# A change to a kernel

A Trainium2 kernel in Tile. Each change is traced through the code before it is run; then its result is given, and at the end why.

## The inputs

From the reference program:

~~~python
D_MODEL = 1024
BATCH = 1
SEQ = 512
DEPTH = 2
HEAD_DIM = 64
ROPE_THETA = 500000.0
ROT_DIMS = HEAD_DIM // 4
NORM_EPS = 1e-6
D_FF = 2816
Q_BLOCK = 128
MASK_BIG = 1e30
NSA_HEADS = 8
NSA_KV_GROUPS = 2
NSA_HPG = NSA_HEADS // NSA_KV_GROUPS
CMP_LEN = 32
CMP_STRIDE = 16
CMP_HIDDEN = 2 * HEAD_DIM
SEL_LEN = 64
SEL_TOPN = 16
SEL_LOCAL = 2
WIN_LEN = 512
DIL_HEADS = 8
DIL_PAIRS = ((128, 1), (512, 4), (2048, 16))
MLA_HEADS = 16
MLA_Q_RANK = 256
MLA_KV_RANK = 128
MLA_NOPE = 64
MLA_ROPE = 32
MLA_V = 64
NSA_Q_W = NSA_HEADS * HEAD_DIM
NSA_KV_W = NSA_KV_GROUPS * HEAD_DIM
NSA_GATE_W = 3 * NSA_HEADS
DIL_W = DIL_HEADS * HEAD_DIM
EVEN_IN_SPLITS = (NSA_Q_W,) + (NSA_KV_W,) * 6 + (NSA_GATE_W,) + (DIL_W,) * 3
EVEN_IN_W = sum(EVEN_IN_SPLITS)
EVEN_OUT_W = NSA_Q_W + DIL_W
MLA_IN_W = MLA_Q_RANK + MLA_KV_RANK + MLA_ROPE
N_EVEN = (DEPTH + 1) // 2
N_ODD = DEPTH // 2
CTX_LEN = 256
GRID_W = 64
N_MIXERS = 3
MIXER_POOL = 0
MIXER_ATTN = 1
MIXER_RET = 2
ATTN_HEADS = 8
def setup_inputs(seed=0):
    out = dict(first_inputs(seed))
    for name, value in second_inputs(seed + 1).items():
        if name != "x":
            out[name + "_2"] = value
    return out
def setup_inputs(seed=0):
    import zlib
    import numpy as np
    out = dict(_drawn_inputs(seed))
    spreads = {}
    factors = {'ffn1_norm': 4.299,
     'ffn2_norm': 4.75,
     'mix_norm': 6.912,
     'nsa_cmp_pos_k': 8.0,
     'nsa_cmp_pos_v': 2.686,
     'mla_q_norm': 8.0,
     'mla_kv_norm': 8.0,
     'final_norm': 2.759,
     'ctx_2': 5.181,
     'ada_b_2': 3.743,
     'pool_b_2': 8.0,
     'pool_scale_2': 3.966,
     'attn_q_gain_2': 8.0,
     'attn_k_gain_2': 8.0,
     'ffn_conv_b_2': 32.722}
    for name, (base, spread) in spreads.items():
        noise = np.random.default_rng([zlib.crc32(name.encode()), seed]).standard_normal(out[name].shape)
        drawn = base * np.exp(spread * noise) if base else spread * noise
        out[name] = jnp.asarray(drawn.astype(out[name].dtype))
    for name, factor in factors.items():
        out[name] = (out[name] * factor).astype(out[name].dtype)
    return out
~~~

## The kernel

This version passes the check below. Parts that the changes do not touch are left out, as marked.

~~~python
import math
from contextlib import ExitStack, contextmanager
import numpy as np
import concourse.bacc as bacc
import concourse.bass as bass
import concourse.tile as tile
from concourse import mybir
from concourse.bass_utils import run_bass_kernel_spmd
F32 = mybir.dt.float32
F32R = mybir.dt.float32r
BF = mybir.dt.bfloat16
I32 = mybir.dt.int32
AF = mybir.ActivationFunctionType
OP = mybir.AluOpType
AX = mybir.AxisListType
PSUM = bass.MemoryType.PSUM
D, S, C, FF = 1024, 512, 256, 2816
KD = D // 128
KF = FF // 128
NB = S // 128
EPS = 1e-6
# ... lines 22 to 31 left out
EV_W = tuple(sum(n for _, n in g) for g in EV_GROUPS)
def _rope_np(theta, pos, dims):
    inv = (np.float32(theta) ** (-np.arange(0, dims, 2, dtype=np.float32) / np.float32(dims))).astype(np.float32)
    ang = pos.astype(np.float32)[:, None] * inv[None, :]
    return np.cos(ang).astype(np.float32), np.sin(ang).astype(np.float32)
def _by_block(t):
    return np.ascontiguousarray(t.reshape(NB, 128, -1).transpose(1, 0, 2))
def constants():
# ... lines 40 to 42 left out
    c["ident"] = np.eye(128, dtype=f)
    c["causal"] = np.where(p[None, :] <= p[:, None], 0.0, NEG).astype(f)
    d = p[:, None] + 384 - np.arange(512)[None, :]
    cnt = ((d >= 0) & (d <= 128)).astype(int) + ((d >= 0) & (d % 4 == 0)) + ((d >= 0) & (d % 16 == 0))
    c["dil"] = np.where(cnt > 0, np.log(np.maximum(cnt, 1)) * 8.0, NEG).astype(f)
    t = np.arange(S)
    n = np.arange(32)
    ok = (16 * n[None, :] + 31 <= t[:, None]) & (n[None, :] < 31)
    c["cmpneg"] = _by_block(np.where(ok, 0.0, NEG).astype(f))
    c["cmpone"] = _by_block(ok.astype(f))
    co, si = _rope_np(500000.0, t, 16)
    c["ropep"] = _by_block(np.concatenate([co, co, -si, si], 1))
    co, si = _rope_np(500000.0, t, 32)
    c["ropem"] = _by_block(np.concatenate([co, co, -si, si], 1))
# ... lines 57 to 62 stand in the diff
            if e < w // 2:
                edge[g, 0, e] = w / (e + w // 2)
            u = 8 - e
            if u < w // 2:
                edge[g, 1, e] = w / (u + w // 2)
    c["edge"] = np.ascontiguousarray(np.broadcast_to(edge.reshape(1, 64), (128, 64)))
    return c
def _cols(v):
    return np.asarray(v).reshape(-1, 128).T
COLS = {}
def _pack_cols(a):
    parts, at = [], 0
    for name, v in a:
# ... lines 76 to 78 left out
        parts.append(m)
    return np.ascontiguousarray(np.concatenate(parts, 1))
def _ktiles(w):
    return w.reshape(w.shape[0] // 128, 128, w.shape[1])
def _up(wa, wb):
    k, n = wa.shape
    a = wa.reshape(KD, 128, n // 128, 128).transpose(2, 1, 0, 3)
    b = wb.reshape(KD, 128, n // 128, 128).transpose(2, 1, 0, 3)
    return np.ascontiguousarray(np.stack([a, b], 2)).reshape(n // 128, 128, 2048)
def _pairs(w, k0, k1):
    n = w.shape[1]
    t = w[k0 * 128:k1 * 128].reshape(k1 - k0, 128, n // 256, 2, 128).transpose(2, 1, 3, 0, 4)
    return np.ascontiguousarray(t).reshape(n // 256, 128, 2 * (k1 - k0) * 128)
def _down(w):
    out = np.zeros((12, 128, 2048), w.dtype)
    for i, (k0, k1) in enumerate(PARTS):
        out[4 * i:4 * i + 4, :, :2 * (k1 - k0) * 128] = _pairs(w, k0, k1)
    return out
def _rows(w, cuts):
    out = []
    for at, n in cuts:
        t = _ktiles(w)[:, :, at:at + n]
        out.append(t)
    t = np.concatenate(out, 2)
    k, _, n = t.shape
    h = k // 2
    return np.ascontiguousarray(t.reshape(2, h, 128, n).transpose(0, 2, 1, 3)).reshape(2, 128, h * n)
def pack(i):
# ... lines 107 to 109 left out
    o["xT"] = np.ascontiguousarray(i["x"][0].T.reshape(KD, 128, S).transpose(1, 0, 2))
    o["ctxT"] = np.ascontiguousarray(i["ctx_2"][0].T.reshape(KD, 128, C).transpose(1, 0, 2))
    up, dn = [], []
    for l in range(2):
        for b in (1, 2):
            up.append(_up(i[f"ffn{b}_w_gate"][l], i[f"ffn{b}_w_up"][l]))
            dn.append(_down(i[f"ffn{b}_w_down"][l]))
    for l in range(2):
        w = i["ffn_w_up_2"][l]
        up.append(_up(w[:, :FF], w[:, FF:]))
        dn.append(_down(i["ffn_w_down_2"][l]))
    o["up"] = np.stack(up)
    o["down"] = np.stack(dn)
    ev = np.zeros((12, 128, 2048), f)
    for g, cuts in enumerate(EV_GROUPS):
# ... lines 125 to 128 left out
    for n in "kv":
        o["cw1" + n] = np.ascontiguousarray(
            i[f"nsa_cmp_{n}_w1"][0].reshape(16, 128, 128).transpose(1, 0, 2)).reshape(128, 2048)
    w2k = i["nsa_cmp_k_w2"][0]
    o["cw2"] = np.ascontiguousarray(np.concatenate([w2k, w2k, i["nsa_cmp_v_w2"][0]], 1))
    o["mlain"] = _rows(i["mla_w_in"][0], ((0, 416),))
    wq = i["mla_w_uq"][0].reshape(2, 128, 4, 4, 96)
    wq = np.concatenate([wq[..., :64].reshape(2, 128, 4, 256), wq[..., 64:].reshape(2, 128, 4, 128)], 3)
    o["wuq"] = np.ascontiguousarray(wq.transpose(2, 1, 0, 3)).reshape(4, 128, 768)
    wk = i["mla_w_ukv"][0].reshape(128, 4, 4, 128)
    wk = np.concatenate([wk[..., :64].reshape(128, 4, 256), wk[..., 64:].reshape(128, 4, 256)], 2)
    o["wukv"] = np.ascontiguousarray(wk).reshape(128, 2048)
    o["mlaout"] = _pairs(i["mla_w_out"][0], 0, 8)
    wqkv = i["attn_w_qkv_2"][0]
# ... lines 143 to 149 stand in the diff
    cols = [("f1", i["ffn1_norm"]), ("f2", i["ffn2_norm"]), ("mix", i["mix_norm"]), ("fin", i["final_norm"]),
            ("nw", i["norm_w_2"]), ("pb", i["pool_b_2"]), ("psc", i["pool_scale_2"]), ("ab", i["ada_b_2"]),
            ("mq", i["mla_q_norm"]), ("mkv", i["mla_kv_norm"]),
            ("cw", i["ffn_conv_w_2"]), ("cb", i["ffn_conv_b_2"]), ("c", i["c_2"]), ("cc", i["c_ctx_2"]),
            ("posk", pk.T), ("posv", pv.T)]
    o["cols"] = _pack_cols(cols)
    o["gains"] = np.ascontiguousarray(np.concatenate([i["attn_q_gain_2"], i["attn_k_gain_2"]], 0).reshape(1, 256))
    return o
class Net:
    def __init__(self, tc, aps, ctx):
        self.tc, self.nc, self.a, self.ctx = tc, tc.nc, aps, ctx
        nc = self.nc
# ... lines 162 to 168 stand in the diff
            nc.sync.dma_start(t, aps["xT"][:, k])
            self.x.append(t)
        self.cols = self.cst.tile([128, aps["cols"].shape[1]], F32, name="cols")
        nc.scalar.dma_start(self.cols, aps["cols"])
        self.ident = self.cst.tile([128, 128], F32, name="ident")
        nc.scalar.dma_start(self.ident, aps["ident"])
        self.identr = self.cst.tile([128, 128], F32R, name="identr")
        nc.vector.tensor_copy(self.identr, self.ident)
        self.identb = self.cst.tile([128, 128], BF, name="identb")
        nc.vector.tensor_copy(self.identb, self.ident)
        causal = self.act.tile([128, 128], F32, name="causal", tag="dg", bufs=2)
# ... lines 180 to 182 left out
        self.ones = self.cst.tile([128, 128], F32, name="ones")
        nc.vector.memset(self.ones, 1.0)
        self.mean = self.cst.tile([128, 1], F32, name="mean")
        nc.vector.memset(self.mean, 1.0 / D)
    def col(self, name, i, n=1):
        at, w = COLS[name]
        assert i + n <= w
        return self.cols[:, at + i:at + i + n]
    @contextmanager
    def phase(self, name, **banks):
        with self.psum(name, **banks):
            with self.sbuf(name) as tp:
                yield tp
    @contextmanager
    def psum(self, name, **banks):
        with self.tc.tile_pool(name=name + "_ps", bufs=1, space=PSUM, reuse_waits="tile") as ps:
            self.ps, self.banks = ps, banks
            yield ps
    @contextmanager
    def sbuf(self, name):
        with self.tc.tile_pool(name=name + "_sb", bufs=1, reuse_waits="tile") as tp:
            self.tp = tp
            yield tp
    def bank(self, tag, name=None, dt=F32, n=512):
        return self.ps.tile([128, n], dt, name=name or tag, tag=tag, bufs=self.banks[tag])
    def tmp(self, tag, bufs, n=512, dt=F32, shape=None, name=None):
        return self.tp.tile(shape or [128, n], dt, name=name or tag, tag=tag, bufs=bufs)
    def raw(self, src, n=2048):
        t = self.wp.tile([128, 2048], F32, name="raw", tag="raw", bufs=2)
        self.nc.sync.dma_start(t[:, :n], src)
        return t
    def unit(self, src, n=2048, chunk=1024):
        nc = self.nc
        raw = self.raw(src, n)
        out = []
        for at in range(0, n, chunk):
            m = min(chunk, n - at)
            h = self.wp.tile([128, 1024], F32R, name="whi", tag="whi", bufs=3)
            l = self.wp.tile([128, 1024], F32R, name="wlo", tag="wlo", bufs=3)
            nc.scalar.copy(h[:, :m], raw[:, at:at + m])
            nc.vector.tensor_tensor(l[:, :m], raw[:, at:at + m], h[:, :m], op=OP.subtract)
            out.append((h, l))
        return out, chunk
    @staticmethod
    def blk(u, at, n=128):
        u, chunk = u
        h, l = u[at // chunk]
        at %= chunk
        assert at + n <= chunk
        return h[:, at:at + n], l[:, at:at + n]
    def mm3(self, ps, w, x, start, stop):
        mm = self.nc.tensor.matmul
        mm(ps, w[0], x[0], start=start, stop=False)
        mm(ps, w[0], x[1], start=False, stop=False)
        mm(ps, w[1], x[0], start=False, stop=stop)
    def split(self, h, l, src, scale=None):
# ... lines 239 to 245 left out
    def rsqrt(self, y, v, tmp):
        nc = self.nc
        nc.vector.tensor_scalar(tmp.bitcast(I32), v.bitcast(I32), 1, None, op0=OP.logical_shift_right)
        nc.vector.tensor_scalar(y.bitcast(I32), tmp.bitcast(I32), -1.0, float(0x5F3759DF), op0=OP.mult, op1=OP.add)
        for _ in range(3):
            nc.vector.tensor_tensor(tmp, y, y, op=OP.mult)
            nc.vector.scalar_tensor_tensor(tmp, tmp, -0.5, v, op0=OP.mult, op1=OP.mult)
            nc.vector.scalar_tensor_tensor(y, tmp, 1.5, y, op0=OP.add, op1=OP.mult)
    def pair(self, k):
        h = self.act.tile([128, S], F32R, name="xh", tag=f"xh{k}")
        l = self.act.tile([128, S], F32R, name="xl", tag=f"xl{k}")
        return h, l
    def squares(self, ss, k, src, scale=1.0):
        nc = self.nc
        if k == 0:
            nc.scalar.activation(ss, src, AF.Square, scale=scale)
        else:
            q = self.act.tile([128, S], F32, name="sq", tag="sq", bufs=2)
            n = src.shape[1]
            nc.scalar.activation(q[:, :n], src, AF.Square, scale=scale)
            nc.vector.tensor_tensor(ss, ss, q[:, :n], op=OP.add)
    def newss(self, n=S):
        t = self.act.tile([128, S], F32, name="ss", tag="ss", bufs=2)
        return t[:, :n]
    def scaled(self, g):
        xs, ss = [None] * KD, []
        def split(k):
            xs[k] = self.pair(k)
            self.split(*xs[k], self.x[k], g(k))
        def sq(k):
            if not ss:
                ss.append(self.newss())
            self.squares(ss[0], k, self.x[k])
        return (xs, ss), split, sq
    def meansq(self, ss, tag="ps", rows=D):
        nc = self.nc
        n = ss.shape[1] // 128
        ps = self.bank(tag, "pr")
        for b in range(n):
            nc.tensor.matmul(ps[:, b:b + 1], ss[:, b * 128:b * 128 + 128], self.mean, start=True, stop=True)
        v = self.act.tile([128, 16], F32, name="rv", tag="rv", bufs=4)
        return ps[:, 0:n], v, n
    def rnorm(self, ss, tag="ps"):
        nc = self.nc
        ps, v, n = self.meansq(ss, tag)
# ... lines 291 to 296 stand in the diff
        ps = self.bank(tag, "pR")
        for b in range(n):
            dg = self.act.tile([128, 128], F32, name="dg", tag="dg", bufs=2)
            nc.vector.tensor_scalar(dg, self.ident, r[:, b:b + 1], None, op0=OP.mult)
            nc.tensor.matmul(ps[:, b * 128:b * 128 + 128], self.ones, dg, start=True, stop=True)
        R = self.tmp(name, 1)
        nc.scalar.copy(R[:, :n * 128], ps[:, :n * 128])
        return R[:, :n * 128]
    def swiglu(self, f, op, after):
        nc = self.nc
        xs, ss = op
        with self.phase(f"ffn{f}", ps=8):
            R = None
            wait = []
            def evac(j, pg, pu):
                gt = self.tmp("gt", 3)
                nc.vector.tensor_tensor(gt, pg, R, op=OP.mult)
                nc.scalar.activation(gt, gt, AF.Silu)
                ut = self.tmp("ut", 3)
                nc.vector.tensor_tensor(ut, pu, R, op=OP.mult)
# ... lines 317 to 320 left out
                al.append((h, l))
            for i, (k0, k1) in enumerate(PARTS):
                al = []
                for j in range(k0, k1):
                    u = self.unit(self.a["up"][f, j])
                    pg, pu = self.bank("ps", "pg"), self.bank("ps", "pu")
                    for k in range(KD):
                        self.mm3(pg, self.blk(u, k * 128), xs[k], k == 0, k == KD - 1)
                    for k in range(KD):
                        self.mm3(pu, self.blk(u, 1024 + k * 128), xs[k], k == 0, k == KD - 1)
                    if j == 0:
                        r = self.rnorm(ss[0])
                        wait = [(j, pg, pu)]
                        continue
                    if j == 1:
                        R = self.spread(r)
# ... lines 337 to 340 left out
                for m2 in range(4):
                    u = self.unit(self.a["down"][f, 4 * i + m2, :, :2 * n * 128], 2 * n * 128)
                    for mm in range(2):
                        m = 2 * m2 + mm
                        ps = self.bank("ps", "pd")
                        for k in range(n):
                            self.mm3(ps, self.blk(u, (mm * n + k) * 128), al[k], k == 0, k == n - 1)
                        nc.vector.scalar_tensor_tensor(self.x[m], ps, 0.5, self.x[m], op0=OP.mult, op1=OP.add)
                        if i == 2:
# ... lines 350 to 358 stand in the diff
            u = self.unit(src[m2])
            for mm in range(2):
                m = 2 * m2 + mm
                ps = self.bank("s", "pd")
                for k in range(KD):
                    self.mm3(ps, self.blk(u, (mm * KD + k) * 128), moving[k], k == 0, k == KD - 1)
                g = 1.0 if gate is None else gate(m)
                nc.vector.scalar_tensor_tensor(self.x[m], ps, g, self.x[m], op0=OP.mult, op1=OP.add)
                for fn in after:
                    fn(m)
        for fn in late:
            for m in range(KD):
                fn(m)
    def rope(self, view, half, tab):
        nc = self.nc
        h = view.shape[1]
        w = 2 * half
# ... lines 376 to 380 left out
        nc.vector.tensor_tensor(u[:, :, 0:half], view[:, :, half:w], tb(w, w + half), op=OP.mult)
        nc.vector.tensor_tensor(u[:, :, half:w], view[:, :, 0:half], tb(w + half, 2 * w), op=OP.mult)
        nc.vector.tensor_tensor(view, t, u, op=OP.add)
    def project(self, units, n, xs, evac, nb=NB, tag="s"):
        ps = {}
        for half in range(2):
            u = self.unit(units[half], 4 * n, 2 * n)
            for b in range(nb):
                if half == 0:
                    ps[b] = self.bank(tag, "pj")
                for kk in range(4):
                    k = 4 * half + kk
                    x = xs[k]
                    xb = (x[0][:, b * 128:b * 128 + 128], x[1][:, b * 128:b * 128 + 128])
                    w = self.blk(u, kk * n, n)
                    self.mm3(ps[b][:, :n], xb, w, k == 0, k == KD - 1)
                if half == 1:
                    evac(b, ps[b])
    def units_attention(self, units, scale, skew=3):
# ... lines 400 to 461 left out
    def even(self, op, after, late):
        nc = self.nc
        a = self.a
        xs, ss = op
        SC = 0.125
        self.o = [None] * KD
        with self.phase("ev", s=4, t=2, o=2) as keep:
# ... lines 469 to 482 left out
            with self.sbuf("ev_a") as tp:
                r = None
                g0, g1 = {}, {}
# ... lines 486 to 698 left out
    def mla(self, op, after, late):
        nc = self.nc
        a = self.a
        xs, ss = op
        self.o = [None] * KD
        scale = 96.0 ** -0.5
        with self.phase("ml", s=4, t=2, o=2) as keep:
# ... lines 706 to 737 left out
            with self.sbuf("ml_b") as tp:
                tok, V, job = {}, {}, {}
# ... lines 740 to 764 left out
                def prep(p):
# ... lines 766 to 769 left out
                    for b in range(NB):
                        for w in range(2):
                            ps = self.bank("t", "tr", F32R)
# ... lines 773 to 777 left out
                            nc.scalar.copy(big[:, w, :, :, b * 128:b * 128 + 128],
                                           ps[0:96].rearrange("p (l h t) -> p l h t", l=2, h=2))
                    job[p] = big
                def qk(p, hh):
                    def fn(s, i, n):
                        big = job[p]
                        qb = slice(i * 128, i * 128 + 128)
                        mm = nc.tensor.matmul
                        mm(s[:, :n], big[:, 0, 0, hh, qb], big[:, 1, 0, hh, :n], start=True, stop=False)
                        mm(s[:, :n], big[:, 0, 1, hh, qb], big[:, 1, 0, hh, :n], start=False, stop=False)
                        mm(s[:, :n], big[:, 0, 0, hh, qb], big[:, 1, 1, hh, :n], start=False, stop=False)
                        mm(s[:, qb], self.identb, self.maskb, start=False, stop=True)
                    return fn
                units = []
                for p in range(8):
                    for i in range(NB):
                        for hh in range(2):
                            h4 = 2 * (p % 2) + hh
                            units.append(dict(
# ... lines 797 to 802 left out
                self.units_attention(units, scale)
            self.residual(a["mlaout"], self.o, after, late)
    def silu_small(self, dst, src):
        nc = self.nc
        nc.scalar.activation(dst, src, AF.Silu)
    def ada_setup(self, pool):
        nc = self.nc
        self.sc = [self.cst.tile([128, KD], F32, name=f"silu{i}") for i in range(2)]
# ... lines 811 to 824 stand in the diff
                    if k == 0:
# ... lines 826 to 839 stand in the diff
        nc = self.nc
        t = self.cst.tile([128, KD], F32, name=name)
        nc.vector.scalar_tensor_tensor(t, self.mod[i][:, 8 * j:8 * j + 8], 1.0, self.col("nw", l * KD, KD),
                                       op0=OP.add, op1=OP.mult)
        if extra is not None:
            nc.vector.tensor_tensor(t, t, extra, op=OP.mult)
        return lambda k: t[:, k:k + 1]
# ... lines 847 to 853 stand in the diff
        nc.vector.tensor_tensor(dst[1], xr, dst[0], op=OP.subtract)
    def cpair(self, k):
        return [self.cp.tile([128, C], F32R, name=f"c{n}", tag=f"c{n}{k}") for n in "hl"]
    def pool_operand(self, k, x, R, A, sh, dst):
# ... lines 858 to 873 stand in the diff
            at = (2 * g + e) * 8
            nc.vector.tensor_tensor(s[:, lo:lo + 8], s[:, lo:lo + 8], self.edge[:, at:at + 8], op=OP.mult)
        nc.vector.scalar_tensor_tensor(s[:, :n], s[:, :n], 1.0 / w, hp[:, 8:n + 8], op0=OP.mult, op1=OP.subtract)
        self.split(dst[0], dst[1], s[:, :n])
    def pool_out(self, ops, n, sg, bsg, resid, after):
        nc = self.nc
        u = self.unit(self.a["poolw"])
# ... lines 881 to 888 stand in the diff
                fn(m)
    def pool_gains(self, name, i):
        nc = self.nc
        t = self.cst.tile([128, 2, KD], F32, name=name)
        nc.vector.tensor_tensor(t[:, 0], self.mod[i][:, 16:24], self.col("psc", 0, KD), op=OP.mult)
        nc.vector.tensor_tensor(t[:, 1], t[:, 0], self.col("pb", 0, KD), op=OP.mult)
        return (lambda m: t[:, 0, m:m + 1]), (lambda m: t[:, 1, m:m + 1])
    def ssq(self, src):
        ss = []
        def sq(k):
            if not ss:
                n = src[k].shape[1]
                ss.append(self.newss() if n == S else self.cp.tile([128, n], F32, name="css", tag="css", bufs=2))
            self.squares(ss[0], k, src[k])
        return ss, sq
    def conv_ffn(self, l, streams, after):
        nc = self.nc
        with self.phase(f"cf{l}", ps=8):
            W = sum(st["n"] for st in streams)
            def conv(ps, n, m, dst):
                nc.scalar.activation(dst, ps[:, :n], AF.Identity, bias=self.col("cb", 44 * l + m),
                                     scale=self.col("cw", (3 * l + 1) * 44 + m))
                nc.vector.scalar_tensor_tensor(dst[:, 1:n], ps[:, 0:n - 1], self.col("cw", 3 * l * 44 + m),
                                               dst[:, 1:n], op0=OP.mult, op1=OP.add)
                nc.vector.scalar_tensor_tensor(dst[:, 0:n - 1], ps[:, 1:n], self.col("cw", (3 * l + 2) * 44 + m),
                                               dst[:, 0:n - 1], op0=OP.mult, op1=OP.add)
            for i, (k0, k1) in enumerate(PARTS):
                al = []
                for j in range(k0, k1):
                    u = self.unit(self.a["up"][4 + l, j])
                    ca, cv = self.tmp("ca", 2, W), self.tmp("cv", 2, W)
                    at = 0
                    for st in streams:
                        n, xs = st["n"], st["xs"]
                        pa, pv = self.bank("ps", "pa"), self.bank("ps", "pv")
                        for p, o in ((pa, 0), (pv, 1024)):
                            for k in range(KD):
                                self.mm3(p[:, :n], self.blk(u, o + k * 128), xs[k], k == 0, k == KD - 1)
                        conv(pa, n, j, ca[:, at:at + n])
# ... lines 928 to 932 left out
                    lo = self.tmp("al", 10, W, dt=F32R)
                    self.split(h, lo, ca)
                    al.append((h, lo))
                n2 = k1 - k0
                for m2 in range(4):
                    u = self.unit(self.a["down"][4 + l, 4 * i + m2, :, :2 * n2 * 128], 2 * n2 * 128)
                    for mm in range(2):
                        m = 2 * m2 + mm
                        at = 0
                        for st in streams:
                            n = st["n"]
                            ps = self.bank("ps", "pd")
                            for k in range(n2):
                                mov = tuple(t[:, at:at + n] for t in al[k])
                                self.mm3(ps[:, :n], self.blk(u, (mm * n2 + k) * 128), mov, k == 0, k == n2 - 1)
                            at += n
                            nc.vector.scalar_tensor_tensor(st["res"][m], ps[:, :n], st["gate"](m), st["res"][m],
                                                           op0=OP.mult, op1=OP.add)
# ... lines 951 to 1024 stand in the diff
                for k in range(KD):
                    hc.append(self.cpair(k))
                    self.modulate(hc[k], ctx[k], R, cg3(k), self.mods(3, 0)(k))
                R = self.spread(self.rnorm(xs_[0]))
                hx = []
                for k in range(KD):
                    hx.append(self.pair(k))
                    self.modulate(hx[k], self.x[k], R, x3(k), self.mods(2, 0)(k))
            xs_, sq = self.ssq(self.x)
            self.attend(hx, hc, (sq,))
            if self.stop == 9:
                return
            with self.phase("fn", ps=8):
                R = self.spread(self.rnorm(xs_[0]))
                hx = []
                for k in range(KD):
                    hx.append(self.pair(k))
                    self.modulate(hx[k], self.x[k], R, x4(k), self.mods(2, 3)(k))
            def out(m):
                nc.sync.dma_start(a["out_0_dram"][:, m], self.x[m])
            self.conv_ffn(1, [dict(n=S, xs=hx, res=self.x, gate=self.mods(2, 5), after=(out,))], ())
    def axial(self, view, tab):
# ... lines 1047 to 1058 left out
        nc.vector.tensor_tensor(view, t, u, op=OP.add)
    def head_norm(self, tiles, h, gain):
# ... lines 1061 to 1063 left out
        for b, t in enumerate(tiles):
            sq = self.tmp("hsq", 2)
# ... lines 1066 to 1074 left out
    def attend(self, hx, hc, after):
        nc = self.nc
        a = self.a
        scale = 128.0 ** -0.5
        self.o = [None] * KD
        NK = S + C
        with self.sbuf("at") as keep, ExitStack() as self.ctx2:
# ... lines 1082 to 1096 left out
            with self.psum("ata", s=6, t=2):
# ... lines 1098 to 1115 left out
                qpool = self.ctx2.enter_context(self.tc.tile_pool(name="atq", bufs=1, reuse_waits="tile"))
                QT = [[qpool.tile([128, 4, S], F32R, name=f"QTa{g}{i}") for i in range(2)] for g in range(2)]
                with self.sbuf("ata"):
# ... lines 1119 to 1125 left out
                    def evq(g):
                        def fn(b, ps):
                            qt[g, b] = self.tmp("qt", 5)
                            nc.scalar.copy(qt[g, b], ps)
# ... lines 1130 to 1140 left out
            with self.psum("atb", s=2, t=2, o=2), self.sbuf("atb") as tp:
# ... lines 1142 to 1169 left out
                def values(u):
# ... lines 1171 to 1175 left out
                    for j in range(6):
                        v = tuple(z[:, 128 * g:128 * g + 128] for z in VT[j])
                        self.mm3(ob, v, tuple(z[:, j] for z in u["pt"]), j == 0, j == 5)
                    if i == 3:
                        self.store(h)(self.obank)
                units = [dict(h=h, i=i) for h in range(8) for i in range(NB)]
# ... lines 1182 to 1190 left out
            with self.psum("atc", s=8):
                self.residual(a["awo"], self.o, after, (), gate=self.mods(2, 2))
def emit(tc, aps, stop=None):
    with ExitStack() as ctx:
        net = Net(tc, aps, ctx)
        net.stop = stop
        nc = tc.nc
        def norm(name, l):
            return lambda k: net.col(name, l * KD + k)
        op, f, q = net.scaled(norm("f1", 0))
# ... lines 1201 to 1203 left out
        net.ada_setup(None)
        def steps(op):
            nxt, f, q = net.scaled(norm("mix", 0))
            yield net.swiglu(0, op, (f, q))
            op = nxt
            nxt, f, q = net.scaled(norm("f2", 0))
            yield net.even(op, (q,), (f,))
            op = nxt
            nxt, f, q = net.scaled(norm("f1", 1))
            yield net.swiglu(1, op, (f, q))
            op = nxt
            nxt, f, q = net.scaled(norm("mix", 1))
            yield net.swiglu(2, op, (f, q))
            op = nxt
# ... lines 1218 to 1231 stand in the diff
        if stop is not None:
            for k in range(KD):
                nc.sync.dma_start(aps["out_0_dram"][:, k], net.x[k])
def kernel(**inputs):
    arrays = pack(inputs)
    nc = bacc.Bacc("TRN2", target_bir_lowering=False, num_devices=1)
    aps = {}
    for name, v in arrays.items():
        aps[name] = nc.dram_tensor(name, v.shape, mybir.dt.from_np(v.dtype), kind="ExternalInput").ap()
    aps["out_0_dram"] = nc.dram_tensor("out_0_dram", (128, KD, S), F32, kind="ExternalOutput").ap()
# ... lines 1242 to 1245 left out
    return np.ascontiguousarray(y.transpose(2, 1, 0)).reshape(1, S, D)
~~~

## The check

Each version is built for the chip and then run in the instruction-level simulator with its race detector on. The run must end, and the outputs must be finite and agree with the reference within bounds. A version can fail by a data race, a semaphore race, a deadlock, NaN or inf, wrong values, a read of memory that it has not written, or a refusal by the build. The simulator fills memory that was never written with NaN and refuses most reads of bytes that still belong to an earlier tile. Tile gives a tile its slot at its first write; tiles of one tag take their slots in the order in which the code first writes them, while other ready work may be reordered; a deadlock over slots is found when the kernel is built. The race detector takes semaphore waits and drains, with what follows from them, as order. Queue order serves between TensorE's matmuls and transposes, except in the row-tile case below; on another engine it does not order a compute instruction's write after an earlier compute instruction's read, whatever the distance. It also counts as data races, when nothing orders them, two engines on one PSUM bank and 32-partition quadrant, reads included; two matmuls from different row tiles of one tiling mode into one bank and quadrant; and two Pool instructions in which different Q7 cores both read or both write the same 16 partitions, the cores being counted from each operand's start partition. A wait on an engine's compute instruction covers its earlier compute instructions. Most reads of SBUF or PSUM bytes last written under another tensor's name are refused, padding included.

## Change 1, to the kernel above

~~~diff
--- before.py
+++ after.py
@@ -57,6 +57,14 @@
     cr, sr = _rope_np(10000.0, t // 64, 64)
     cc, sc = _rope_np(10000.0, t % 64, 64)
     c["ropea"] = _by_block(np.concatenate([cr, cr, cc, cc, -sr, sr, -sc, sc], 1))
+    band = np.zeros((4, 3, 128, 144), f)
+    for g, w in enumerate((2, 4, 8, 16)):
+        lo, hi = np.clip(t - w // 2, 0, S), np.clip(t + w // 2, 0, S)
+        full = ((t[:, None] >= lo[None, :]) & (t[:, None] < hi[None, :])) / (hi - lo)[None, :].astype(f) - np.eye(S)
+        for v, b in enumerate((0, 1, 3)):
+            a, z = max(0, 128 * b - 8), min(S, 128 * b + 136)
+            band[g, v, :, :z - a] = full[128 * b:128 * b + 128, a:z]
+    c["band"] = np.ascontiguousarray(band.transpose(2, 0, 1, 3)).reshape(128, 12 * 144)
     edge = np.ones((4, 2, 8), f)
     for g, w in enumerate((2, 4, 8, 16)):
         for e in range(8):
@@ -143,7 +151,7 @@
     o["aqkv"] = np.stack([_rows(wqkv, ((at, 512),)) for at in (1024, 0, 512)]).reshape(6, 128, 2048)
     o["awo"] = _pairs(i["attn_w_o_2"][0], 0, 8)
     o["poolw"] = np.ascontiguousarray(
-        i["pool_w_2"][0].reshape(4, 2, 128, 2, 128).transpose(2, 0, 3, 1, 4)).reshape(128, 2048)
+        i["pool_w_2"][0].reshape(4, 2, 128, 256).transpose(2, 0, 1, 3)).reshape(128, 2048)
     aw = i["ada_w_2"].reshape(2, KD, 128, 24, 256).transpose(0, 3, 2, 1, 4)
     o["adaw"] = np.ascontiguousarray(aw).reshape(2, 24, 128, 2048)
     pk, pv = (i[f"nsa_cmp_pos_{n}"][0].reshape(16, 2, 64).transpose(1, 2, 0).reshape(128, 16) for n in "kv")
@@ -162,7 +170,7 @@
         self.cst = ctx.enter_context(tc.tile_pool(name="cst", bufs=1))
         self.wp = ctx.enter_context(tc.tile_pool(name="wp", bufs=1))
         self.act = ctx.enter_context(tc.tile_pool(name="act", bufs=1))
-        self.extra = []
+        self.extra, self.later, self.ticks, self.every = [], [], 0, 2
         self.x = []
         for k in range(KD):
             t = self.cst.tile([128, S], F32, name=f"x{k}")
@@ -291,6 +299,16 @@
         nc.vector.tensor_scalar(v[:, 0:n], ps, EPS, None, op0=OP.add)
         self.rsqrt(v[:, 4:4 + n], v[:, 0:n], v[:, 8:8 + n])
         return v[:, 4:4 + n]
+    def roots(self, ss, ss2):
+        nc = self.nc
+        r1 = self.rnorm(ss)
+        ps, v, n = self.meansq(ss2)
+        nc.vector.tensor_tensor(v[:, 0:n], ps, r1, op=OP.mult)
+        nc.vector.tensor_tensor(v[:, 0:n], v[:, 0:n], r1, op=OP.mult)
+        nc.vector.tensor_scalar(v[:, 0:n], v[:, 0:n], EPS, None, op0=OP.add)
+        self.rsqrt(v[:, 4:4 + n], v[:, 0:n], v[:, 8:8 + n])
+        nc.vector.tensor_tensor(v[:, 12:12 + n], v[:, 4:4 + n], r1, op=OP.mult)
+        return r1, v[:, 12:12 + n]
     def spread(self, r, tag="ps", name="R"):
         nc = self.nc
         n = r.shape[1]
@@ -350,9 +368,18 @@
                             for fn in after:
                                 fn(m)
                     self.tick()
+            self.flush()
     def tick(self):
-        if self.extra:
-            self.extra.pop(0)()
+        self.ticks += 1
+        if self.ticks % self.every == 0:
+            self.flush()
+            if self.extra:
+                self.later = [fn() for fn in self.extra.pop(0)]
+    def flush(self):
+        for fn in self.later:
+            if fn is not None:
+                fn()
+        self.later = []
     def residual(self, src, moving, after, late, gate=None):
         nc = self.nc
         for m2 in range(4):
@@ -811,14 +838,14 @@
         for i, n in enumerate(("c", "cc")):
             nc.scalar.activation(self.sc[i], self.col(n, 0, KD), AF.Silu)
         self.mod = [self.cst.tile([128, 48], F32, name=f"mod{i}") for i in range(4)]
-        def job(l, j):
+        accs = {}
+        def gather(l, j):
             raw = self.tmp("adaw", 1, 2048)
             nc.sync.dma_start(raw, self.a["adaw"][l, j])
-            ps = None
             for c in range(2):
                 if l == 1 and c == 1 and j >= 8:
                     continue
-                acc = self.tmp("adaacc", 2, 256)
+                acc = accs[l, j, c] = self.tmp("adaacc", 3, 256)
                 for k in range(KD):
                     w = raw[:, 256 * k:256 * k + 256]
                     s = self.sc[c][:, k:k + 1]
@@ -826,14 +853,21 @@
                         nc.vector.tensor_scalar(acc, w, s, None, op0=OP.mult)
                     else:
                         nc.vector.scalar_tensor_tensor(acc, w, s, acc, op0=OP.mult, op1=OP.add)
-                if ps is None:
-                    ps = self.bank("ps", "pa")
+        def total(l, j):
+            ps = self.bank("ps", "pa")
+            for c in range(2):
+                if (l, j, c) not in accs:
+                    continue
+                acc = accs[l, j, c]
                 for i in range(2):
                     nc.tensor.matmul(ps[:, 2 * c + i:2 * c + i + 1], acc[:, 128 * i:128 * i + 128],
                                      self.ones[:, 0:1], start=True, stop=True)
                 nc.vector.tensor_tensor(self.mod[2 * l + c][:, 2 * j:2 * j + 2], ps[:, 2 * c:2 * c + 2],
                                         self.col("ab", 48 * l + 2 * j, 2), op=OP.add)
-        self.extra = [lambda l=l, j=j: job(l, j) for l in range(2) for j in range(24)]
+        def job(l, j):
+            gather(l, j)
+            return lambda: total(l, j)
+        self.extra += [[lambda l=l, j=j: job(l, j)] for l in range(2) for j in range(24)]
     def mods(self, i, j):
         return lambda k: self.mod[i][:, 8 * j + k:8 * j + k + 1]
     def gain(self, name, l, j, i, extra=None):
@@ -847,7 +881,7 @@
     def modulate(self, dst, x, R, A, sh):
         nc = self.nc
         n = x.shape[1]
-        xr = self.tmp("xr", 2)[:, :n]
+        xr = self.tmp("xr", 2, n)
         nc.vector.tensor_tensor(xr, x, R, op=OP.mult)
         nc.scalar.activation(dst[0], xr, AF.Identity, bias=sh, scale=A)
         nc.vector.tensor_scalar(xr, xr, A, sh, op0=OP.mult, op1=OP.add)
@@ -858,16 +892,16 @@
         nc = self.nc
         n = x.shape[1]
         g, w = k // 2, 2 << (k // 2)
-        hp = self.tmp("hp", 3, S + 16)[:, :n + 16]
+        hp = self.tmp("hp", 3, n + 16)
         nc.gpsimd.memset(hp[:, 0:8], 0.0)
         nc.gpsimd.memset(hp[:, n + 8:n + 16], 0.0)
-        xr = self.tmp("xr", 2)[:, :n]
+        xr = self.tmp("xr", 2, n)
         nc.vector.tensor_tensor(xr, x, R, op=OP.mult)
         nc.vector.tensor_scalar(hp[:, 8:n + 8], xr, A, sh, op0=OP.mult, op1=OP.add)
         s, j0, d = hp, 8 - w // 2, 1
         while d < w:
             m = n + w - 2 * d
-            t = self.tmp("win", 3, S + 16)
+            t = self.tmp("win", 3, n + 16)
             nc.vector.tensor_tensor(t[:, :m], s[:, j0:j0 + m], s[:, j0 + d:j0 + d + m], op=OP.add)
             s, j0, d = t, 0, 2 * d
         for e, lo in ((0, 0), (1, n - 8)):
@@ -881,8 +915,8 @@
         for m in range(KD):
             ps = self.bank("ps", "pp")
             for k in range(2):
-                self.mm3(ps[:, :n], self.blk(u, (m * 2 + k) * 128), ops[m // 2 * 2 + k], k == 0, k == 1)
-            t = self.tmp("xr", 2)[:, :n]
+                self.mm3(ps[:, :n], self.blk(u, ((m // 2 * 2 + k) * 2 + m % 2) * 128), ops[m // 2 * 2 + k], k == 0, k == 1)
+            t = self.tmp("xr", 2, n)
             nc.scalar.activation(t, ps[:, :n], AF.Identity, bias=bsg(m), scale=sg(m))
             nc.vector.tensor_tensor(resid[m], resid[m], t, op=OP.add)
             for fn in after:
@@ -951,74 +985,127 @@
                             if i == 2:
                                 for fn in st["after"]:
                                     fn(m)
-    def second(self, fin):
+    def context(self):
         nc = self.nc
         a = self.a
-        with ExitStack() as self.cps:
-            cp = self.cps.enter_context(self.tc.tile_pool(name="second", bufs=1, reuse_waits="tile", side="right"))
-            self.cp = cp
+        self.cps = ExitStack()
+        self.cp = cp = self.cps.enter_context(
+            self.tc.tile_pool(name="second", bufs=1, reuse_waits="tile", side="right"))
+        self.ctx_tiles = ctx = [cp.tile([128, C], F32, name=f"ctx{k}") for k in range(KD)]
+        self.edge = cp.tile([128, 64], F32, name="edge")
+        self.hc = hc = [None] * KD
+        box = {}
+        def load():
+            for k in range(KD):
+                nc.sync.dma_start(ctx[k], a["ctxT"][:, k])
+            nc.sync.dma_start(self.edge, a["edge"])
+            box["g1"] = self.gain("cg1", 0, 1, 1)
+            box["g2"] = self.gain("cg2", 1, 4, 1)
+            box["sg"] = self.pool_gains("csg", 1)
+        def stats():
+            cs, sq = self.ssq(ctx)
+            for k in range(KD):
+                sq(k)
+            box["ss"] = cs[0]
+        def root():
+            box["r"] = self.rnorm(box["ss"])
+        def wide():
+            box["R"] = self.spread(box["r"], name="Rc")
+            box["ops"] = []
+        def operand(k):
+            box["ops"].append(self.cpair(k))
+            self.pool_operand(k, ctx[k], box["R"], box["g1"](k), self.mods(1, 0)(k), box["ops"][k])
+        def mix():
+            self.pool_out(box["ops"], C, *box["sg"], ctx, ())
+        def mod(k):
+            hc[k] = self.cpair(k)
+            self.modulate(hc[k], ctx[k], box["R"], box["g2"](k), self.mods(1, 3)(k))
+        def shift():
+            w = self.raw(a["poolw"])
+            ps = [self.bank("ps", "psh") for _ in range(2)]
+            for g in range(4):
+                for k in range(2):
+                    nc.tensor.matmul(ps[g // 2][0:1, 256 * (g % 2):256 * (g % 2) + 256], self.mods(0, 0)(2 * g + k),
+                                     w[:, (2 * g + k) * 256:(2 * g + k) * 256 + 256], start=k == 0, stop=k == 1)
+            row = self.tmp("shrow", 1, 1024)
+            for i in range(2):
+                nc.scalar.copy(row[0:1, 512 * i:512 * i + 512], ps[i][0:1])
+            box["row"] = row
+        def shift2():
+            self.shw = cp.tile([128, 1024], F32, name="shw")
+            for i in range(2):
+                ps = self.bank("ps", "psb")
+                nc.tensor.matmul(ps, self.ones[0:1, :], box["row"][0:1, 512 * i:512 * i + 512], start=True, stop=True)
+                nc.scalar.copy(self.shw[:, 512 * i:512 * i + 512], ps)
+        self.extra = [[load], [stats], [root], [wide]]
+        self.extra += [[lambda k=k: operand(k)] for k in range(KD)]
+        self.extra += [[mix], [stats], [root], [wide]]
+        self.extra += [[lambda k=k: mod(k), lambda k=k: mod(k + 1)] for k in range(0, KD, 2)]
+        self.extra += [[shift], [shift2]]
+    def second(self, op, fin):
+        nc = self.nc
+        a = self.a
+        assert not self.extra
+        if True:
+            xa, ss1 = op
+            ctx, hc = self.ctx_tiles, self.hc
             gf = self.col("fin", 0, KD)
-            ctx = []
-            for k in range(KD):
-                t = cp.tile([128, C], F32, name=f"ctx{k}")
-                nc.scalar.dma_start(t, a["ctxT"][:, k])
-                ctx.append(t)
-            self.edge = cp.tile([128, 64], F32, name="edge")
-            nc.scalar.dma_start(self.edge, a["edge"])
-            cg1 = self.gain("cg1", 0, 1, 1)
-            cg2 = self.gain("cg2", 1, 4, 1)
             cg3 = self.gain("cg3", 2, 1, 3)
-            x1 = self.gain("xg1", 0, 1, 0, gf)
             x2 = self.gain("xg2", 1, 4, 0)
             x3 = self.gain("xg3", 2, 1, 2)
             x4 = self.gain("xg4", 3, 4, 2)
-            xsg = self.pool_gains("xsg", 0)
-            csg = self.pool_gains("csg", 1)
-            with self.phase("pool", ps=8):
-                cs, sq = self.ssq(ctx)
-                for k in range(KD):
-                    sq(k)
-                R = self.spread(self.rnorm(cs[0]))
-                ops = []
-                for k in range(KD):
-                    ops.append(self.cpair(k))
-                    self.pool_operand(k, ctx[k], R, cg1(k), self.mods(1, 0)(k), ops[k])
-                cs, sq = self.ssq(ctx)
-                self.pool_out(ops, C, *csg, ctx, (sq,))
-                R = self.spread(self.rnorm(cs[0]))
-                hc = []
-                for k in range(KD):
-                    hc.append(self.cpair(k))
-                    self.modulate(hc[k], ctx[k], R, cg2(k), self.mods(1, 3)(k))
-                r1 = self.rnorm(fin[0][0])
-                ps, v, n = self.meansq(fin[1][0])
-                nc.vector.tensor_tensor(v[:, 0:4], ps, r1, op=OP.mult)
-                nc.vector.tensor_tensor(v[:, 0:4], v[:, 0:4], r1, op=OP.mult)
-                nc.vector.tensor_scalar(v[:, 0:4], v[:, 0:4], EPS, None, op0=OP.add)
-                self.rsqrt(v[:, 4:8], v[:, 0:4], v[:, 8:12])
-                nc.vector.tensor_tensor(v[:, 12:16], v[:, 4:8], r1, op=OP.mult)
-                R12 = self.spread(v[:, 12:16])
+            sg, bsg = self.pool_gains("xsg", 0)
+            with self.phase("pool", ps=8) as tp:
+                band = tp.tile([128, 12, 144], F32, name="band")
+                nc.scalar.dma_start(band, a["band"].rearrange("p (v n) -> p v n", v=12))
+                u = self.unit(a["poolw"])
+                zt = [tp.tile([128, 1024], F32, name=f"z{b}") for b in range(NB)]
+                r1 = None
+                for half in range(2):
+                    zp = [self.bank("ps", "pz") for _ in range(NB)]
+                    for g in (2 * half, 2 * half + 1):
+                        for b in range(NB):
+                            for k in range(2):
+                                x = tuple(t[:, b * 128:b * 128 + 128] for t in xa[2 * g + k])
+                                self.mm3(zp[b][:, 256 * (g % 2):256 * (g % 2) + 256], x,
+                                         self.blk(u, (2 * g + k) * 256, 256), k == 0, k == 1)
+                    if half == 0:
+                        zp0 = zp
+                r1, v = self.roots(ss1[0], fin[0])
+                n = 0
+                for half, z in enumerate((zp0, zp)):
+                    for b in range(NB):
+                        nc.vector.scalar_tensor_tensor(zt[b][:, 512 * half:512 * half + 512], z[b], v[:, b:b + 1],
+                                                       self.shw[:, 512 * half:512 * half + 512],
+                                                       op0=OP.mult, op1=OP.add)
                 R1 = self.spread(r1, name="Rb")
-                ops = []
-                for k in range(KD):
-                    ops.append(self.pair(k))
-                    self.pool_operand(k, self.x[k], R12, x1(k), self.mods(0, 0)(k), ops[k])
-                    nc.vector.scalar_tensor_tensor(self.x[k], self.x[k], gf[:, k:k + 1], R1, op0=OP.mult, op1=OP.mult)
                 xs_, sq = self.ssq(self.x)
-                self.pool_out(ops, S, *xsg, self.x, (sq,))
+                y = []
+                for m in range(KD):
+                    t = self.tmp("xr", 2)
+                    nc.vector.tensor_tensor(t, self.x[m], R1, op=OP.mult)
+                    nc.scalar.activation(self.x[m], t, AF.Identity, bias=bsg(m), scale=gf[:, m:m + 1])
+                    ps = self.bank("ps", "pp")
+                    for b in range(NB):
+                        lo, hi = max(0, 128 * b - 8), min(S, 128 * b + 136)
+                        vr = (0, 1, 1, 2)[b]
+                        nc.tensor.matmul(ps[:, lo:hi], zt[b][:, 128 * m:128 * m + 128],
+                                         band[:, 3 * (m // 2) + vr, 0:hi - lo], start=b == 0, stop=b == NB - 1)
+                    nc.vector.scalar_tensor_tensor(self.x[m], ps, sg(m), self.x[m], op0=OP.mult, op1=OP.add)
+                    sq(m)
                 R = self.spread(self.rnorm(xs_[0]))
                 hx = []
                 for k in range(KD):
                     hx.append(self.pair(k))
                     self.modulate(hx[k], self.x[k], R, x2(k), self.mods(0, 3)(k))
             if self.stop == 7:
-                return
+                return self.cps.close()
             cs, csq = self.ssq(ctx)
             xs_, xsq = self.ssq(self.x)
             self.conv_ffn(0, [dict(n=C, xs=hc, res=ctx, gate=self.mods(1, 5), after=(csq,)),
                               dict(n=S, xs=hx, res=self.x, gate=self.mods(0, 5), after=(xsq,))], ())
             if self.stop == 8:
-                return
+                return self.cps.close()
             with self.phase("an", ps=8):
                 R = self.spread(self.rnorm(cs[0]))
                 hc = []
@@ -1218,14 +1305,17 @@
             nxt, f, q = net.scaled(norm("f2", 1))
             yield net.mla(op, (q,), (f,))
             op = nxt
-            s1, q1 = net.ssq(net.x)
+            net.context()
+            net.every = 1
+            gx = net.gain("xg1", 0, 1, 0, net.col("fin", 0, KD))
+            nxt, f, q = net.scaled(gx)
             s2 = []
             def q2(k):
                 if not s2:
                     s2.append(net.newss())
                 net.squares(s2[0], k, net.x[k], net.col("fin", k))
-            yield net.swiglu(3, op, (q1, q2))
-            yield net.second((s1, s2))
+            yield net.swiglu(3, op, (f, q, q2))
+            yield net.second(nxt, s2)
         for i, _ in enumerate(steps(op)):
             if stop is not None and i + 1 >= min(stop, 7):
                 break
~~~

### Trace

1. Hunks in order.
 - constants: new array `band`, shape 128 x (12*144).
 - pack: `poolw` layout becomes [128, (2g+k)*256 + column].
 - Net init: `later`, `ticks`, `every = 2`.
 - `roots`: new helper, two `meansq` calls (two PSUM banks of tag "ps", two "rv" tiles).
 - swiglu, `tick`, `flush`: jobs run every `every` ticks; returned closures run later.
 - `ada_setup`: `gather` (tags "adaw", "adaacc" with 3 buffers) split from `total` (one bank).
 - `modulate`, `pool_operand`: temporaries sized by n. `pool_out`: new weight index.
 - `context`: right-side pool "second", 22 job groups for the fourth swiglu.
 - `second`: pool mixing of x by token-major matmuls, banks "pz", then band matmuls.
 - `emit`: context call, `every = 1`, new gain and `scaled` operand, `second(nxt, s2)`.

2. Band values. Does the matrix equal the old window? The old sum starts at `8 - w // 2` in a tile with offset 8, so it covers t-w/2 to t+w/2-1; `lo, hi` give the same range, clipped, divided by its length. A source block b reaches t from 128b-7 to 128b+135, inside the printed 128b-8 to 128b+136. Blocks b=1 and b=2 are interior and equal: a=120, z=264 and 248, 392. Row `3 * (m // 2) + vr` matches the transpose (2,0,1,3). This closes.

3. Weight layout. `(2 * g + k) * 256` for a 256-wide block: for g=1,k=1 it is 768..1024, inside chunk 0; for g=3,k=1 it is 1792..2048, inside chunk 1. In `pool_out`, m=5,k=1 gives (5*2+1)*128 = 1408 = (2*2+1)*256+128, the second half of group 2, row tile 1. Right.

4. Ada jobs. Is a partial result lost or a slot blocked? `gather` writes at most two of three "adaacc" slots; `tick` calls `flush` before the next gather, so `total` reads come first in code. `self.flush()` stands inside the swiglu phase, so tiles do not outlive their pool. The matmul into column `2*c+i` has start set and is a whole one-step group, so clearing the bank's bits harms no other group. The two `c` reads on VectorE and matmuls in one bank belong to one tile, and Tile serializes same-bank accesses. Closed.

5. Tick count. Do 48 jobs finish before `self.extra = [[load], ...]` overwrites the list? The printed `self.tick()` gives 12 per swiglu; lines 337 to 340 are left out and may hold another. With one per j from 1 to 21 there would be 33 each, 99 over three swiglus, 49 pops for 48 jobs; the fourth would have 33 ticks for 4+8+4+4+2 = 22 groups. The deciding line is not printed, so the `assert not self.extra` stays open and the verdict does not rest on it.

6. Context jobs. `box["R"]` is tag "Rc" with one buffer; its second first-write follows all `operand` reads in code. `shift`: `mods(0,0)` is a [128,1] F32 stationary, raw `w` an F32 moving, output `ps[0:1, 256 columns]`; the second group in a bank starts after the first has ended, so clearing bits is harmless. ScalarE reads row 0 of both banks, all 512 columns written. `shift2` contracts over one partition, ones[0:1] with row[0:1], both written. A constant shift cancels under the band in any case, as each column of it sums to zero. Closed.

7. Band matmuls into "pp". Do overlapping columns accumulate properly? b=0 with start covers 0..136; b=1 covers 120..264: columns 120..136 have the bit set and add, 136..264 have it clear and overwrite. The Trainium skill's PSUM page says a matmul with `first_mm` clears the bits of the whole 2 KiB bank on the quadrants written, so this works for all four blocks. No column of 0..512 is left unwritten. Closed.

8. "pz" banks, the token-major part. The phase is `self.phase("pool", ps=8)`, and `bank` makes [128, 512] F32 tiles, 2 KiB, with `bufs=self.banks[tag]` = 8. The PSUM page gives 8 banks per partition, so tag "ps" is all of PSUM.
 - half 0: `zp = [self.bank("ps", "pz") for _ in range(NB)]` gives four tiles, first written at g=0, b=0..3, then written at g=1. Slots 1 to 4.
 - `zp0 = zp` keeps them; no read is issued.
 - half 1: four more, first written at g=2. Slots 5 to 8.
 No tile of the eight has been evacuated when the loop ends.

9. Next line: `r1, v = self.roots(ss1[0], fin[0])`. Inside, `r1 = self.rnorm(ss)` calls `meansq`, which does `ps = self.bank(tag, "pr")` with tag "ps" and writes it with `nc.tensor.matmul(ps[:, b:b + 1], ss..., self.mean, ...)`. That is the ninth tile of an eight-slot tag. Could a slot be free? The first eight tiles are read only in `nc.vector.scalar_tensor_tensor(zt[b]..., z[b], v[:, b:b + 1], ...)`, after `roots`. A tile is released after all its accessors, so each slot waits for that instruction.

10. Does that reader wait for the ninth tile? `v` is `v[:, 12:12 + n]`, the product of the second rsqrt and `r1`. `r1` is computed from `ps` of the first `meansq`, and the second `meansq` takes a tenth bank. So: ninth bank's first write waits for the release of a "pz" tile; that release waits for the STT; the STT waits for `v`; `v` waits for the ninth bank. A cycle.

11. Can reordering break it? Could the "pr" matmul be scheduled before half 1's banks, since it depends only on `ss`? Tiles of one tag are first written in code order, and all eight "pz" tiles stand before "pr". The tags are the same "ps"; no second PSUM tag exists in this phase, and none of the "pz" tiles has an earlier release. The cycle holds on every schedule.

12. Remaining places. The STT takes one PSUM input, `z[b]`, with `shw` and the scalar in SBUF: legal. `ss` tag with 2 buffers holds the two sums of the fourth swiglu; `xs_` takes its slot after `roots`. `xa` tags xh/xl are rewritten by `hx` after their last matmul. The SBUF total cannot be formed from printed lines.

13. Weighing. Data layout, band arithmetic and ada splitting hold. The bank count of the pool phase does not: eight held accumulators plus one needed to free them. That is certain on every schedule and would be found at build time. The tick count and SBUF space are only unprinted possibilities. The forecast is a deadlock over PSUM slots.

Verdict before the run: it deadlocks (chance of passing: 3 in 100).

### Result

The version deadlocked.

~~~text
DeadlockException: Deadlock detected!
Tile raw_18441 (needed by I-18442, InstDMACopy from kernel.py::220) is waiting for a slot of tag 'raw' (without tag= or offset=, a tile's tag is its name) of pool 'wp' (bufs=2); all of that tag's slots are held by raw_18181, raw_18311.
Tile pr_17797 (needed by I-17798, InstMatmult from kernel.py::293) is waiting for a slot of tag 'ps' of pool 'pool_ps' (bufs=8); all of that tag's slots are held by pz_17693, pz_17694, pz_17695, pz_17696, pz_17745, pz_17746, pz_17747, pz_17748.
Tile whi_18187 (needed by I-18189, InstTensorCopy from kernel.py::230) is waiting for a slot of tag 'whi' (without tag= or offset=, a tile's tag is its name) of pool 'wp' (bufs=3); all of that tag's slots are held by whi_18053, whi_18057, whi_18183.
If the tiles on a line above must be live at the same time, raise bufs= for their tag or give some of them another tag.
  line 1332, in kernel: with tile.TileContext(nc) as tc:
~~~

## Trying a fix

Steps 8 to 11 found it. `pr_17797`, written at line 293, finds the eight slots of tag 'ps' held by `pz_17693` to `pz_17696` and `pz_17745` to `pz_17748`, whose readers need its result. The `raw` and `whi` lines concern pool `wp`. The roots must come before the `pz` tiles.

~~~diff
--- before.py
+++ after.py
@@ -1061,5 +1061,5 @@
                 u = self.unit(a["poolw"])
                 zt = [tp.tile([128, 1024], F32, name=f"z{b}") for b in range(NB)]
-                r1 = None
+                r1, v = self.roots(ss1[0], fin[0])
                 for half in range(2):
                     zp = [self.bank("ps", "pz") for _ in range(NB)]
@@ -1072,6 +1072,4 @@
                     if half == 0:
                         zp0 = zp
-                r1, v = self.roots(ss1[0], fin[0])
-                n = 0
                 for half, z in enumerate((zp0, zp)):
                     for b in range(NB):
~~~

The two `pr` tiles are now written first, and their readers depend on no `pz` tile, so their slots come free. At most eight `pz` tiles are then held, and their readers wait only for finished roots and `self.shw`. The later `pR` bank follows those readers in code. `r1` and `v` hold two of four `rv` slots. The remaining risk is a numeric or race fault in the new shift, band or context code, hidden so far by the failed build. Chance of passing: 80 in 100.

The patched version stopped with an error in the simulator.

~~~text
RuntimeError: I-17864: start=False matmul into pp_17862 accumulates into some of its elements and overwrites others (their has_written bits differ): an earlier matmul of the group wrote a different footprint
~~~

### A second try, on top of the first

The deadlock is gone, and a fault that it hid now shows: the build ended and the simulator stopped at `I-17864` on `pp_17862`. In `second` the band matmul for b=0, with start set, writes columns 0 to 136 and clears the other bits of the bank. The matmul for b=1 has start=False and covers 120 to 264: its first 16 columns are set and add, while 128 are clear and overwrite. The check refuses such a mix, which step 7 took as sound. Blocks 2 and 3 mix at 248 to 264 and 376 to 392. The repair has to set all 512 bits before any partial footprint. A zero matmul does so, after which every band matmul only adds, as the `self.maskb` matmul does in `mla`. The other printed groups of the change keep one footprint each.

~~~diff
--- before.py
+++ after.py
@@ -1059,4 +1059,6 @@
                 band = tp.tile([128, 12, 144], F32, name="band")
                 nc.scalar.dma_start(band, a["band"].rearrange("p (v n) -> p v n", v=12))
+                nil = tp.tile([128, 128], F32, name="nil")
+                nc.vector.memset(nil, 0.0)
                 u = self.unit(a["poolw"])
                 zt = [tp.tile([128, 1024], F32, name=f"z{b}") for b in range(NB)]
@@ -1085,9 +1087,10 @@
                     nc.scalar.activation(self.x[m], t, AF.Identity, bias=bsg(m), scale=gf[:, m:m + 1])
                     ps = self.bank("ps", "pp")
+                    nc.tensor.matmul(ps, nil, self.shw[:, 0:S], start=True, stop=False)
                     for b in range(NB):
                         lo, hi = max(0, 128 * b - 8), min(S, 128 * b + 136)
                         vr = (0, 1, 1, 2)[b]
                         nc.tensor.matmul(ps[:, lo:hi], zt[b][:, 128 * m:128 * m + 128],
-                                         band[:, 3 * (m // 2) + vr, 0:hi - lo], start=b == 0, stop=b == NB - 1)
+                                         band[:, 3 * (m // 2) + vr, 0:hi - lo], start=False, stop=b == NB - 1)
                     nc.vector.scalar_tensor_tensor(self.x[m], ps, sg(m), self.x[m], op0=OP.mult, op1=OP.add)
                     sq(m)
~~~

The zero matmul writes all 512 columns with start set, and `self.shw` is fully written and finite, so its product is zero. Each of the four band matmuls then meets only set bits, and the overlaps of 16 columns still add. The tile `nil` adds 512 bytes per partition, and the space left is not printed. Eight matmuls are added. What remains is that space and the values of the later code, which the first run did not reach. Chance of passing: 84 in 100.

The patched version passed the check.

The passing run confirms that both refusals are gone and the values agree; it was not made on a chip. Moving `roots` cures the slot cycle but gives up placing the `pz` matmuls ahead of it. The zero matmul only quiets the simulator's check: by the chip's per-element rule the sums are the same without it. "The roots must come before" and "has to set all 512 bits" overstate: reading four banks early, or matmuls of uniform footprint, would also meet the rules.

## Why change 1 failed

Tiles of one tag take their slots in the order in which the code first writes them, and a slot comes free only after its tile's last reader. That reader may not depend on a later tile of the tag when the earlier ones hold every slot and none of them can be released without that later tile. Before the change no bank was held across the root computation: each earlier bank of the pool phase had a reader that did not need `r1` or `v`, and the mixing matmuls came after `R12`.

The second fault has another rule, which the simulator's message states for matmuls checked as this kernel's are: one with start=False must meet `has_written` bits that are all set or all clear over its output. The Trainium skill's PSUM page describes the chip per element, adding where the bit is set and overwriting where it is clear, so by that page the refused form gives the intended sums. Before the change the mixing used full-width matmuls over one footprint per bank, so the question did not arise.

On a chip. The build stops while the instructions are being ordered, so no program exists and nothing reaches a chip.

The trace in hindsight. Steps 8 to 11 hold and decided the first run. Step 7 describes the chip's per-element rule rightly, but its "this works for all four blocks" did not survive the check, which refuses a matmul that mixes adding and overwriting. The band form that mixes the two was never run to its values.

Step 5 left open `assert not self.extra`, because it rested on left-out lines. The first result settles it: `pz` instructions were created after that assert, so it held. The assert covers only the list that `context` builds. That the 48 ada jobs had run before `context` replaced their list is borne out by the passing run, since a read of columns of `self.mod` left unwritten would have been refused. Step 12 could not total the SBUF space; the patched version was built and passed, so its tiles fit, `nil` included.

To carry over. When a change holds several tiles of one tag until a value is ready, look for tiles of that tag that the value's own computation first writes after them. If the held tiles leave too few slots for those that must be live at once, and no held tile can be released without the value, the slots form a cycle. Tiles of that computation that are released one after another can share one free slot. Where matmuls of one group overlap only in part, the simulator's check also wants each one without start to meet bits that are all set or all clear.
